# A change to a kernel

A Trainium2 kernel in raw Bass. Each change is traced through the code before it is run; then its result is given, and at the end why.

## The inputs

From the reference program:

~~~python
D_MODEL = 4096
BATCH = 1
SEQ = 256
DEPTH = 1
MIX_WIDTH = D_MODEL
BRANCH_WIDTH = MIX_WIDTH // 4
HEAD_DIM = 128
N_FOX_HEADS = BRANCH_WIDTH // HEAD_DIM
N_SB_HEADS = BRANCH_WIDTH // HEAD_DIM
SSM_GROUP = 16
N_SSM_GROUPS = BRANCH_WIDTH // SSM_GROUP
SSM_STATE = 64
LRU_BLOCKS = 16
LRU_BLOCK = BRANCH_WIDTH // LRU_BLOCKS
CONV_WIDTH = 4
LRU_C = 8.0
Q_BLOCK = 128
RMS_EPS = 1e-6
N_IN = 12 * BRANCH_WIDTH + N_FOX_HEADS
kernel_name = "hybrid_fox_sb_s5_rglru_parallel"
~~~

The reference program's inputs, by name, type and shape:

~~~text
x: float32 [1, 256, 4096]
g_pre: float32 [1, 4096]
w_in: float32 [1, 4096, 12296]
b_forget: float32 [1, 8]
ssm_a_re: float32 [1, 64, 64]
ssm_a_im: float32 [1, 64, 64]
ssm_log_dt: float32 [1, 64]
ssm_b_re: float32 [1, 64, 64, 16]
ssm_b_im: float32 [1, 64, 64, 16]
ssm_c_re: float32 [1, 64, 16, 64]
ssm_c_im: float32 [1, 64, 16, 64]
ssm_d: float32 [1, 1024]
w_glu: float32 [1, 1024, 1024]
b_glu: float32 [1, 1024]
conv_w: float32 [1, 4, 1024]
conv_b: float32 [1, 1024]
w_rgate: float32 [1, 16, 64, 64]
b_rgate: float32 [1, 1024]
w_igate: float32 [1, 16, 64, 64]
b_igate: float32 [1, 1024]
lru_lambda: float32 [1, 1024]
w_out: float32 [1, 4096, 4096]
g_post: float32 [1, 4096]
~~~

## The kernel

This version passes the check below. Parts that the changes do not touch are left out, as marked.

~~~python
import math
from contextlib import ExitStack
import concourse.bass as bass
from concourse import mybir
F32 = mybir.dt.float32
F32R = mybir.dt.float32r
BF16 = mybir.dt.bfloat16
ACT = mybir.ActivationFunctionType
ALU = mybir.AluOpType
AX = mybir.AxisListType
P = 128
D = 4096
# ... lines 13 to 19 left out
KC = 2
CH = NK // KC
CW = KC * BLK
RING = 4
LEAD = RING - 1
# ... lines 25 to 34 left out
LRU_C = 8.0
ROUND = 1.5 * 2.0 ** 23
TWO_PI = 6.283185
PI_1 = 6.28125
PI_2 = 0.0019350051879882812
PI_3 = 2.0 * math.pi - 6.28125 - 0.0019350051879882812
NEG = -1.0e30
SSM0, LRU0, FOX0, SB0, KEY0 = 0, FT, 2 * FT, 3 * FT, 4 * FT
PC = {}
_at = 0
for _name, _n in (("g_pre", NK), ("a_re", 32), ("a_im", 32), ("log_dt", 32), ("b_forget", TT * FT),
                  ("ssm_d", FT), ("lam", FT), ("lru", FT * 9)):
    PC[_name] = (_at, _at + _n)
    _at += _n
# ... lines 49 to 55 stand in the diff
B11, B22, T1, B21, T3, T2, T4 = range(S_OPS)
RAW_SLOT = {B11: 0, B22: 3, T1: 2, B21: 1, T3: 0, T2: 3, T4: 1}
RAW_LAST = {0: T3, 1: T4, 2: T1, 3: T2}
RAW_ORDER = (2, 0, 3, 1)
def both(t):
    return tuple((n, 2 * t + c) for n in range(2) for c in range(2))
def lower_first(t):
    return tuple((n, 2 * t + c) for n in (1, 0) for c in range(2))
def one_column(n, c):
    return tuple((n, c + i) for i in range(RING))
# ... lines 66 to 73 stand in the diff
PAIR_OF = [p for p, pair in enumerate(GROUPS) for _ in pair]
N_GROUPS = len(KIND)
GROUP0 = [PAIR_OF.index(p) for p in range(N_PAIRS)]
OP0 = [sum(S_OPS if isinstance(kind, int) else RING for kind in KIND[:n]) for n in range(N_GROUPS + 1)]
N_OPS = OP0[N_GROUPS]
SEVENS = [n for n in range(N_GROUPS) if isinstance(KIND[n], int)]
LAST_SEVEN = [max(n for n in SEVENS if PAIR_OF[n] == p) for p in range(N_PAIRS)]
OPS0 = B_OUT * CH + GLU_CH
RAW0 = OPS0 // RING
RING5_AT = 2 * RING
SLOT_AT_END = (N_OPS - RING5_AT + RING) % PAIR_RING
OUT_LAST = N_OUT_BLOCKS - 1
OWN_SUMS = ((1, 0), (0, 0), (0, 1), (1, 1))
EARLY_WEIGHS = (0, 1, 2, 4, 5, 6)
OWN_SUMS_LAST = ((0, 0), (0, 1), (1, 0), (1, 1))
def op_place(m):
    n = max(g for g in range(N_GROUPS) if OP0[g] <= m)
    return n, m - OP0[n]
def column_end(p, n):
    ends = [OP0[g] + i + 1 for g in range(N_GROUPS) if PAIR_OF[g] == p and not isinstance(KIND[g], int)
            for i, (column, _) in enumerate(KIND[g]) if column == n]
    return max(ends) if p < N_PAIRS - 1 else N_OPS + len([1 for column, _ in TAIL if column == 0])
def half_of(g):
    return 0 if g == 0 else (g + 1) % 2
def before_in_half(g):
    return g - 1 if g == 1 else g - 2
def raw_count(g):
    return 1 if g == 0 else (g - 1) // 2 + 2 if half_of(g) == 0 else g // 2
def raw_last_op(g, j):
    return OP0[g] + (RAW_LAST[j] if isinstance(KIND[g], int) else j)
def raw_slot(g, i):
    return RAW_SLOT[i] if isinstance(KIND[g], int) else i
def hybrid_trunk(nc, x, par, bt, ct, wfg, wglu, wri, gpost, wall, out):
    ctx = ExitStack()
    with ctx:
        def sb(name, shape, dt=F32):
            return ctx.enter_context(nc.sbuf_tensor(name, shape, dt))
        def sem(name):
            return ctx.enter_context(nc.semaphore(name))
# ... lines 113 to 116 left out
        with nc.sbuf_tensor("br_r", [P, 6 * FT, T], F32R) as br_r:
            pass
        br = sb("br", [P, 6 * FT, T])
        with nc.sbuf_tensor("y_vals", [P, TT, 2 * BW], F32R) as y_vals:
            pass
        vals = sb("vals", [P, TT, 2 * BW])
        with nc.sbuf_tensor("w_hi_last", [P, CW], F32R) as cross_r:
            pass
        cross = sb("cross", [P, JB, T])
        with nc.sbuf_tensor("scr_r", [P, D + CW], F32R) as scr_r:
# ... lines 127 to 135 left out
        ident_b = sb("ident_b", [P, P], BF16)
        causal = sb("causal", [P, P], BF16)
        strict = sb("strict", [P, P], BF16)
        main = ctx.enter_context(nc.psum_tensor("main", [P, 4, BLK], F32))
        side = ctx.enter_context(nc.psum_tensor("side", [P, 4, BLK], F32))
        x_rows = br[:, 0:32, :].rearrange("p (a k) t -> p a (k t)", a=TT)
        mixed = br[:, 0:32, :].rearrange("p (a k) t -> p a (k t)", a=TT)
        g_rows = vals[:, :, :].rearrange("p a n -> p (a n)")
        w_hi_last, w_lo_last = cross_r[:, :], scr_r[:, D:D + CW]
        diag = cross[:, 0, 0:P]
        pe_banks = [main[:, 0, :], main[:, 1, :], side[:, 2, :]]
        PE_COLS = len(pe_banks) * BLK
        raw_two = [scr[:, 2048 + CW * j:2048 + CW * (j + 1)] for j in range(RING - 1)]
# ... lines 149 to 155 stand in the diff
        square_outs = [side[:, 0, :], side[:, 3, :]]
        ss_pair = small[:, 76:80]
        junk = later[:, :].bitcast(BF16)
        def split_slot(m):
            s = m % RING if m < RING5_AT else (m - RING5_AT + RING) % PAIR_RING
            if s == RING:
                return scr_r[:, 0:CW], scr_r[:, CW:2 * CW]
            return w_hi[:, s, :], w_lo[:, s, :]
        def slot_free(m):
            return OPS0 + m - (RING if m < RING5_AT else PAIR_RING) + 1
        def out_slot(c):
            return (SLOT_AT_END + c) % RING
        def out_slot_free(c):
            return OPS0 + N_OPS + c - (PAIR_RING if c < RING - SLOT_AT_END else RING) + 1
# ... lines 170 to 175 stand in the diff
        wf_raw = scr[:, 0:256].rearrange("p (k n) -> p k n", k=NK)
        wf_pad = scr[:, 1024:2048].rearrange("p (k n) -> p k n", k=NK)
        fl_sel = small[:, 64:64 + FT]
        u_sum = [vals[:, :, :].rearrange("p a (k t) -> p (a k) t", t=T), br[:, 32:48, :]]
        s5tmp = scr[:, 256:800].rearrange("p (n f) -> p n f", n=17)
        vflat = vals[:, :, :].rearrange("p a n -> p (a n)")
        s5_m1, s5_m2, s5_g = vflat[:, 0:512], vflat[:, 512:1024], vflat[:, 1024:1536]
        s5_h = [vflat[:, 1536:2048], vflat[:, 2048:2560], scr[:, 256:768], scr[:, 4400:4912]]
        s5_sin = [vflat[:, 2560:3072], vflat[:, 3072:3584]]
        s5_cos = [vflat[:, 3584:3840], vflat[:, 3840:4096]]
        s5_y = main[:, 3, 0:T]
        logits = side[:, 3, 0:T]
        rows = cross[:, :, :].rearrange("p j t -> p (j t)").rearrange("p (a n) -> p a n", a=TT)
# ... lines 189 to 234 left out
        x_in = [sem(f"x_in{n}") for n in range(D // BLK)]
        par_in, wf_in = sem("par_in"), sem("wf_in")
        raw_in = [sem(f"raw_in{n}") for n in range(RING)]
        hi_ready, lo_ready = sem("hi_ready"), sem("lo_ready")
        raw_half, hi_half, lo_half = sem("raw_half"), sem("hi_half"), sem("lo_half")
        w_used = sem("w_used")
        tm_done = sem("tm_done")
        bank_free = sem("bank_free")
        t_done, t_free = sem("t_done"), sem("t_free")
        squared, rms_act, rms_dve = sem("squared"), sem("rms_act"), sem("rms_dve")
        xt_done, u_hi, u_lo = sem("xt_done"), sem("u_hi"), sem("u_lo")
        consts, const_steps = sem("consts"), sem("const_steps")
        pa, pd = sem("pa"), sem("pd")
        wf_zero, wf_ready, u_ready = sem("wf_zero"), sem("wf_ready"), sem("u_ready")
        fl_mm, fl_act, fl_dve = sem("fl_mm"), sem("fl_act"), sem("fl_dve")
        bt_in, ct_in, p5_ready, su_ready = sem("bt_in"), sem("ct_in"), sem("p5_ready"), sem("su_ready")
        s5_ang, s5_frac, s5_trig, s5_cosd = sem("s5_ang"), sem("s5_frac"), sem("s5_trig"), sem("s5_cosd")
        s5_cq, s5_cprime = sem("s5_cq"), sem("s5_cprime")
        s5_bmm, s5_cmm, s5_dve, s5_done, side_free = (sem(n) for n in
                                                      ("s5_bmm", "s5_cmm", "s5_dve", "s5_done", "side_free"))
        gelu_done, wr_in = sem("gelu_done"), sem("wr_in")
        y_hi, y_lo = sem("y_hi"), sem("y_lo")
        lru_v, lru_mm, lru_act, lru_done = sem("lru_v"), sem("lru_mm"), sem("lru_act"), sem("lru_done")
        glu_act, glu_free, glu_sig, glu_applied = (sem(n) for n in ("glu_act", "glu_free", "glu_sig", "glu_applied"))
        lf_ready, qs_ready, vs_ready = sem("lf_ready"), sem("qs_ready"), sem("vs_ready")
        dec_mm, neg_f_out, neg_f_in, bias_copy, bias_ready, at_biased = (sem(n) for n in (
            "dec_mm", "neg_f_out", "neg_f_in", "bias_copy", "bias_ready", "at_biased"))
        at_scores, at_max, at_exp, at_inv, at_norm = (sem(n) for n in
                                                      ("at_scores", "at_max", "at_exp", "at_inv", "at_norm"))
        at_tr, at_ptd, at_out, at_o = sem("at_tr"), sem("at_ptd"), sem("at_out"), sem("at_o")
        sb_act, sb_dve = sem("sb_act"), sem("sb_dve")
        mix_hi, mix_lo = sem("mix_hi"), sem("mix_lo")
        comb_sum, comb_hi, comb_lo = sem("comb_sum"), sem("comb_hi"), sem("comb_lo")
        weighed = sem("weighed")
        raw_x = [sem(f"raw_x{n}") for n in range(RING)]
        t_sum, t1_in, p1_out, s_sum, c_sum = (sem(n) for n in ("t_sum", "t1_in", "p1_out", "s_sum", "c_sum"))
        g_in, xl_in = sem("g_in"), [sem("xl_in0"), sem("xl_in1")]
        o_sq, o_ss = sem("o_sq"), sem("o_ss")
        fin_act, fin_dve, fin_sum, stored = (sem(n) for n in ("fin_act", "fin_dve", "fin_sum", "stored"))
        fin_base, fin_diag, fin_pe, fin_row = (sem(n) for n in ("fin_base", "fin_diag", "fin_pe", "fin_row"))
        N_CONST = 8
        T_AT, S5_T_AT = 1, 4
        LAST = RING + 1
        FOX_AT, SB_AT = (T_AT, 6, 11), (T_AT, 7, 13)
# ... lines 279 to 285 stand in the diff
        TURN_AT, TRIG_AT = (CH - 2, 0, 3, 6), (0, 1, 4, 7)
        V_READ = B_G1 * TT
        IN_FREE = N_IN_BLOCKS * TT
        T_GATE = B_V
        block = ctx.enter_context(nc.Block())
        @block.sync
        def _(sp):
            def load_x(n):
                for a in range(TT):
                    sp.dma_start(x_rows[:, a, n * BLK:(n + 1) * BLK],
                                 x[a * P:(a + 1) * P, n * BLK:(n + 1) * BLK]).then_inc(x_in[n], 16)
            def load(b, c):
                sp.dma_start(w_raw[:, c % RING, :],
                             wall[bass.ds(b, 1), :, c * CW:(c + 1) * CW].rearrange("b p n -> (b p) n")
                             ).then_inc(raw_in[c % RING], 16)
            load_x(0)
            sp.dma_start(w_raw[:, 0, 0:BLK], wall[0, :, 0:BLK]).then_inc(raw_half, 16)
            sp.dma_start(w_raw[:, 0, BLK:CW], wall[0, :, BLK:CW]).then_inc(raw_in[0], 16)
# ... lines 304 to 314 left out
            def load_glu(f):
                sp.dma_start(w_raw[:, f % RING, :], wglu[f:f + 1, :, :].rearrange("f p n -> (f p) n")
                             ).then_inc(raw_in[f % RING], 16)
# ... lines 318 to 334 left out
            def load_group(g):
                seven = isinstance(KIND[g], int)
                for j in RAW_ORDER if seven else range(RING):
# ... lines 338 to 342 left out
                    n, c = (j // KC, 2 * KIND[g] + j % 2) if seven else KIND[g][j]
                    sp.dma_start(raw_at(g, j), wall[B_OUT + 2 * PAIR_OF[g] + n, :, c * CW:(c + 1) * CW]
                                 ).then_inc(raw_x[j] if half_of(g) else raw_in[j], 16)
            for g in range(1, N_GROUPS):
                load_group(g)
            for c, (n, k) in enumerate(TAIL):
# ... lines 349 to 352 left out
                sp.dma_start(w_raw[:, c % RING, :], wall[N_BLOCKS - 2 + n, :, k * CW:(k + 1) * CW]
                             ).then_inc(raw_in[c % RING], 16)
            for n, (a, lo, hi) in enumerate(pieces):
# ... lines 356 to 359 left out
        def _(pe):
            def chunk_tm(b, c, bank0, free, mixed_parts=False, past=0, slot0=0):
                pe.wait_ge(lo_ready, b * CH + (past + c + 1))
                if mixed_parts:
                    pe.wait_ge(mix_lo, KC * (c + 1))
                s = (slot0 + c) % RING
                for a in range(TT):
                    if c == 0:
                        free(a)
                    for kk in range(KC):
                        k = KC * c + kk
# ... lines 371 to 378 left out
            def first_chunk():
                for k in range(KC):
# ... lines 381 to 425 left out
            for c in range(CH):
                for k in range(max(KC * c + 2, 4), min(KC * c + 4, NK)):
# ... lines 428 to 430 left out
                else:
                    pe.wait_ge(u_lo, KC * (c + 1))
# ... lines 433 to 502 left out
            def v_block(i):
                for c in range(CH):
# ... lines 505 to 510 left out
                    for a, at in enumerate(LRU_AT):
# ... lines 512 to 549 left out
            def scores(h):
                pe.wait_ge(qs_ready, h + 1)
                key = br[:, KEY0 + h, :]
# ... lines 553 to 593 left out
            def pair_product(m, parts, bank, first, last):
                pe.wait_ge(lo_ready, OPS0 + m + 1)
                hi, lo = split_slot(m)
                for kk in range(KC):
# ... lines 598 to 601 left out
                    mm = pe.matmul(bank, u_l, wh, start=False, stop=(last and kk == KC - 1))
                return mm
            def mixed_parts(k0, a):
                return lambda kk: (acts[:, k0 + kk, a * P:(a + 1) * P], acts[:, k0 + kk, T + a * P:T + (a + 1) * P])
            def comb_parts(t, j):
                both = comb(t, j)
                return lambda kk: (both[:, kk, 0:P], both[:, kk, P:2 * P])
            def seven_set(g):
                m, p, t = OP0[g], PAIR_OF[g], KIND[g]
                k0 = 2 * KC * t
                first, last = g == min(n for n in SEVENS if PAIR_OF[n] == p), g == LAST_SEVEN[p]
                border = p > 0 and g == GROUP0[p]
                if p == 0:
                    pe.wait_ge(mix_lo, k0 + 2 * KC)
# ... lines 616 to 622 stand in the diff
                pair_product(m + B22, comb_parts(t, 3), P3_BANK, border, False).then_inc(w_used, 1)
                if border:
                    pe.wait_ge(s_sum, 4 * p)
                pair_product(m + T1, comb_parts(t, 0), P5_BANK, first, last).then_inc(w_used, 1)
                if border:
                    pe.wait_ge(c_sum, 4 * p - 2)
                pair_product(m + B21, mixed_parts(k0 + KC, 0), P2_BANK, border, False).then_inc(w_used, 1)
                pair_product(m + T3, comb_parts(t, 2), P7_BANK, first, last).then_inc(w_used, 1)
                pair_product(m + T2, comb_parts(t, 1), P6_BANK, first, last).then_inc(w_used, 1)
                if border:
                    pe.wait_ge(c_sum, 4 * p - 1)
                pair_product(m + T4, mixed_parts(k0 + KC, 1), P4_BANK, border, False).then_inc(w_used, 1)
            def plain_group(g):
                p = PAIR_OF[g]
                for i, (n, c) in enumerate(KIND[g]):
                    m = OP0[g] + i
# ... lines 639 to 644 left out
                    if p == 0:
                        pe.wait_ge(mix_lo, KC * (c + 1))
# ... lines 647 to 651 left out
                    pair_product(m, mixed_parts(KC * c, 0), top, fresh, last)
                    if fresh and n == 0:
                        pe.wait_ge(bank_free, IN_FREE)
                    first_low = fresh or (p > 0 and g == GROUP0[p] + 1 and (n, i) == (1, KC))
                    if first_low and p > 0:
                        pe.wait_ge(c_sum, 4 * p)
                    pair_product(m, mixed_parts(KC * c, 1), low, first_low, last).then_inc(w_used, 1)
            def tail_product(c, bank, a, last):
                pe.wait_ge(lo_ready, OPS0 + N_OPS + c + 1)
                s = out_slot(c)
                for kk in range(KC):
                    k = KC * TAIL[c][1] + kk
# ... lines 664 to 669 left out
                    mm = pe.matmul(bank, u_l, wh, start=False, stop=(last and kk == KC - 1))
                return mm
            def tail():
                for c in range(N_TAIL - LAST):
                    n = TAIL[c][0]
                    top, low = (P3_BANK, X22_BANK) if n else (P2_BANK, P4_BANK)
                    tail_product(c, top, 0, c == KC - 1)
                    tail_product(c, low, 1, c == KC - 1).then_inc(w_used, 1)
# ... lines 678 to 681 left out
            def last_rows():
                cols = lambda ap, n: ap[:, n * BLK:(n + 1) * BLK]
                pe.wait_ge(xl_in[1], 16 * FT)
                pe.wait_ge(s_sum, 4 * N_PAIRS)
                pe.wait_ge(c_sum, 4 * N_PAIRS - TT)
                for n, bank in enumerate(pe_banks):
                    pe.matmul(bank, ident[:, :], cols(x_late[1], n), start=True, stop=False)
                pe.wait_ge(fin_diag, 1)
                for n, bank in enumerate(pe_banks):
                    pe.matmul(bank, diag, cols(mixed[:, 1, :], n), start=False, stop=True).then_inc(fin_pe, 1)
            for g in range(N_GROUPS):
                if g in SEVENS:
# ... lines 694 to 697 left out
            last_rows()
        @block.scalar
        def _(act):
            def high(b, c):
                act.wait_ge(raw_in[c % RING], b * (16 * CH // RING) + 16 * (c // RING + 1))
                if not (isinstance(b, int) and b * CH + c < RING):
                    act.wait_ge(w_used, b * CH + (c - RING + 1))
                act.activation(w_hi[:, c % RING, :], w_raw[:, c % RING, :], ACT.Copy).then_inc(hi_ready, 1)
            def high_pair(m):
                g, i = op_place(m)
                j = raw_slot(g, i)
                if m == RING5_AT:
                    act.wait_ge(at_o, 2 * FT)
                if g in SEVENS and i in (T1, T2, T3, T4):
                    sums = SEVENS.index(g)
                    if i == T1:
                        act.wait_ge(t1_in, 16 * (sums + 1))
                    else:
                        act.wait_ge(t_sum, 3 * sums + {T2: 1, T3: 2, T4: 3}[i])
                else:
                    act.wait_ge(raw_x[j] if half_of(g) else raw_in[j],
                                16 * (raw_count(g) if half_of(g) else RAW0 + raw_count(g)))
                act.wait_ge(w_used, slot_free(m))
                act.activation(split_slot(m)[0], raw_at(g, j), ACT.Copy).then_inc(hi_ready, 1)
            def high_out(c):
                act.wait_ge(raw_in[c % RING], 16 * (RAW0 + raw_count(N_GROUPS - 1) + c // RING + 1))
                if c < N_TAIL - 1:
                    act.wait_ge(w_used, out_slot_free(c))
                    act.activation(w_hi[:, out_slot(c), :], w_raw[:, c % RING, :],
                                   ACT.Copy).then_inc(hi_ready, 1)
                else:
                    act.activation(w_hi_last, w_raw[:, c % RING, :], ACT.Copy).then_inc(hi_ready, 1)
            def take_rows(b, place, func, scale, past=0):
# ... lines 731 to 736 left out
            def take_turned(n):
                act.wait_ge(t_done, n + 1)
                act.activation(br[:, bass.ds(n * JB, JB), :], turned, ACT.Copy).then_inc(t_free, 1)
# ... lines 740 to 742 left out
            act.activation(small[:, 145:146], small[:, 144:145], ACT.Copy)
# ... lines 744 to 750 left out
            def take_high(k):
                act.wait_ge(xt_done, k + 1)
                act.activation(acts[:, k, 0:T], side[:, k % 4, 0:T], ACT.Copy,
# ... lines 754 to 756 left out
            for k in range(4):
                take_high(k)
                if k == 1:
                    act.wait_ge(raw_half, 16)
                    act.activation(w_hi[:, 0, 0:BLK], w_raw[:, 0, 0:BLK], ACT.Copy).then_inc(hi_half, 1)
                    act.wait_ge(raw_in[0], 16)
                    act.activation(w_hi[:, 0, BLK:CW], w_raw[:, 0, BLK:CW], ACT.Copy).then_inc(hi_ready, 1)
# ... lines 764 to 766 left out
            for c in range(CH):
                for k in range(max(KC * c + 2, 4), min(KC * c + 4, NK)):
# ... lines 769 to 776 left out
                if c == CH - 1:
                    act.wait_ge(rms_dve, 8)
                    take_rows(0, in_rows, ACT.Copy, rstd)
# ... lines 780 to 784 left out
            def turns(f, j):
                act.wait_ge(p5_ready, f + 1)
                turn = s5_now[:, j:j + 1]
                act.activation(s5_a, steps_t, ACT.Copy, scale=turn).then_inc(s5_ang, 1)
                act.activation(s5_k, steps_t, ACT.Copy, scale=turn, bias=ROUND).then_inc(s5_ang, 1)
                act.wait_ge(s5_ang, f * (3 * SJ) + 3 * j + 2)
                act.activation(s5_k, s5_k, ACT.Copy, bias=-ROUND).then_inc(s5_ang, 1)
            act.wait_ge(wf_ready, 1)
            load_inputs(0)
            def src_block(i):
                for c in range(CH):
                    high(i, c + LEAD)
# ... lines 797 to 810 left out
                    if c == FL_AT[1] and i == FL_BLOCK:
                        act.wait_ge(fl_mm, 1)
                        act.activation(fl_rows, logits, ACT.Copy).then_inc(fl_act, 1)
# ... lines 814 to 820 left out
                    if c == FL_AT[7] and i == FL_BLOCK:
                        act.wait_ge(dec_mm, 1)
                        act.activation(neg_f[:, :], side[0:FT, 1, 0:T], ACT.Copy, scale=-1.0).then_inc(side_free, 1)
                        act.wait_ge(side_free, 1)
                        act.dma_start(neg_rows, neg_f[:, :]).then_inc(neg_f_out, 16)
                    if c == CH - 1:
                        take_rows(i, in_rows, ACT.Copy, rstd)
# ... lines 828 to 830 left out
            def s5_block(i):
# ... lines 832 to 842 left out
                for c in range(CH):
                    if c == TRIG_AT[0]:
                        tables(0)
                    high(i + B_QK, c + LEAD)
# ... lines 847 to 860 left out
                    if c == CH - 1:
                        take_rows(i + B_QK, in_rows, ACT.Copy, rstd_qk)
# ... lines 863 to 865 left out
            def v_block(i):
                past = 0 if isinstance(i, int) and i == 0 else GLU_CH
                for c in range(CH):
                    high(i + B_V, past + c + LEAD)
                    if c == S5_T_AT + 1 and isinstance(i, int) and i == 0:
                        take_turned(B_V - 1)
                    if c == 2 and isinstance(i, int) and i == 0:
                        act.wait_ge(side_free, FT + 1)
                        act.activation(br[:, SSM0:SSM0 + FT, :], br[:, SSM0:SSM0 + FT, :],
                                       ACT.Gelu_apprx_tanh).then_inc(gelu_done, 1)
                    if c in Y_AT and isinstance(i, int) and i == 0:
                        k, group = y_groups[Y_AT.index(c)]
                        act.wait_ge(gelu_done, 1)
                        act.activation(group[:, :, 0:T], br[:, SSM0 + k:SSM0 + k + group.shape[1], :],
                                       ACT.Copy).then_inc(y_hi, 1)
# ... lines 881 to 885 left out
                    for a, at in enumerate(LRU_AT):
# ... lines 887 to 906 left out
                    if c == CH - 1:
                        take_rows(i + B_V, lambda a: vals[:, a, bass.ds(i * BLK, BLK)], ACT.Copy, rstd, past)
# ... lines 909 to 913 left out
            for f in range(GLU_CH):
                high(GLU_B, f + LEAD)
# ... lines 916 to 925 left out
            def copy_weights(h):
                act.wait_ge(at_tr, h + 1)
                act.activation(at_pt, side[:, 1, 0:3 * P], ACT.Copy).then_inc(at_ptd, 1)
# ... lines 929 to 931 left out
            def fox_block(i):
                for c in range(CH):
                    high(i + B_G1, GLU_CH + c + LEAD)
# ... lines 935 to 942 left out
                            act.activation(at_p[:, P:3 * P], at_e[:, P:3 * P], ACT.Exp, bias=row_max[:, 1:2],
                                           accum_out=row_sum[:, 1:2]).then_inc(at_exp, 1)
                    if c == CH - 2:
                        act.activation(small[:, 146:147], later[:, 0:1], ACT.Silu)
                    if c == CH - 1:
                        take_gate(i + B_G1)
            fox_block(0)
            with act.Fori(1, B_G2 - B_G1) as i:
                fox_block(i)
            def mix_high(c):
                for k in range(KC * c, KC * (c + 1)):
                    act.wait_ge(t_free, T_GATE + k // JB + 1)
                    act.activation(acts[:, k, 0:T], br[:, k, :], ACT.Copy).then_inc(mix_hi, 1)
# ... lines 956 to 963 stand in the diff
                    if isinstance(i, int) and c in MIX_AT:
                        act.wait_ge(w_used, (B_OUT - 1) * CH + GLU_CH + MIX_AT.index(c) + 1)
                        mix_high(MIX_AT.index(c))
                    for a in range(2):
                        h = i * 2 + (FT + a)
                        if c == SB_AT[a] + 1:
                            act.wait_ge(at_biased, h + 1)
                            act.activation(at_e, side[:, 0, 0:3 * P], ACT.Abs).then_inc(sb_act, 1)
                            act.wait_ge(sb_act, i * 6 + 3 * a + 1)
                            act.activation(at_e, at_e, ACT.Exp, scale=-1.0).then_inc(sb_act, 1)
                            act.wait_ge(sb_act, i * 6 + 3 * a + 2)
                            act.activation(at_e, at_e, ACT.Ln, bias=1.0).then_inc(sb_act, 1)
                        if c == SB_AT[a] + 3:
# ... lines 977 to 993 left out
            def first_product_out(p):
                act.wait_ge(w_used, OPS0 + OP0[LAST_SEVEN[p]] + B11 + 1)
                n1 = 2 * p
                act.activation(mixed[:, 0, n1 * BLK:(n1 + 1) * BLK], P1_BANK, ACT.Copy).then_inc(p1_out, 1)
            def pair_squares(p):
                if p:
                    act.wait_ge(o_ss, 2 * p)
                for n_sum, (n, a) in enumerate(OWN_SUMS):
                    q = 2 * (1 - n) + a
                    act.wait_ge(c_sum, 4 * p + n_sum + 1)
# ... lines 1004 to 1008 left out
            def last_pair_squares():
                p = N_PAIRS - 1
                act.wait_ge(o_ss, 2 * p)
                for a in range(TT):
                    act.wait_ge(c_sum, 4 * p + OWN_SUMS_LAST.index((0, a)) + 1)
                    act.wait_ge(o_sq, 4 * p + a)
                    act.activation(junk, mixed[:, a, 2 * p * BLK:(2 * p + 1) * BLK], ACT.Square,
                                   accum_out=ss_pair[:, a:a + 1]).then_inc(o_sq, 1)
            for m in range(LEAD, N_OPS):
                g, i = op_place(m)
                p = PAIR_OF[g]
                high_pair(m)
                if p == 0 and MIX_LATE + LEAD <= m < MIX_LATE + LEAD + CH - len(MIX_AT):
# ... lines 1022 to 1029 stand in the diff
                    first_product_out(p)
                if p == N_PAIRS - 1 and g == LAST_SEVEN[p] and i < RING:
                    act.wait_ge(w_used, OPS0 + OP0[g - 1])
                    late_weights(2 * i)
                    late_weights(2 * i + 1)
            for c in range(N_TAIL):
                high_out(c)
                if c < RING:
                    act.wait_ge(w_used, OPS0 + OP0[N_GROUPS - 1])
                    late_load(0, 2 * c)
                    late_load(0, 2 * c + 1)
                else:
                    act.wait_ge(w_used, OPS0 + N_OPS)
                    late_load(1, 2 * (c - RING))
# ... lines 1044 to 1048 left out
            for a in range(TT):
                act.wait_ge(c_sum, 4 * N_PAIRS - TT + a + 1)
# ... lines 1051 to 1058 left out
            act.activation(diag, ident[:, :], ACT.Copy, scale=rstd[:, 1:2]).then_inc(fin_diag, 1)
            for n, bank in enumerate(pe_banks):
                cols = slice(n * BLK, (n + 1) * BLK)
                act.wait_ge(fin_pe, n + 1)
                act.activation(mixed[:, 1, cols], bank, ACT.Copy).then_inc(fin_row, 1)
# ... lines 1064 to 1066 left out
        def _(dve):
# ... lines 1068 to 1200 left out
            for c in range(CH):
                for k in range(max(KC * c + 2, 4), min(KC * c + 4, NK)):
# ... lines 1203 to 1211 left out
            def take_source(f):
                dve.tensor_scalar(s5_u, br[:, SSM0 + f, :], 1.0, None, ALU.mult).then_inc(su_ready, 1)
# ... lines 1214 to 1231 left out
            def src_block(i):
                for c in range(CH):
                    low(i, c + LEAD)
# ... lines 1235 to 1261 left out
            both = lambda ap: ap.unsqueeze(1).to_broadcast([P, 2, T])
            def add_source(f):
                dve.wait_ge(s5_cmm, f + 1)
                y = br[:, SSM0 + f, :] if isinstance(f, int) else br[:, bass.ds(f + SSM0, 1), :].rearrange(
# ... lines 1266 to 1268 left out
            def s5_block(i):
                for c in range(CH):
                    low(i + B_QK, c + LEAD)
                    if c == 0 and not (isinstance(i, int) and i == 0):
                        add_source(i - 1)
                    if c // 3 < SJ:
# ... lines 1275 to 1278 left out
                        if part == 0:
# ... lines 1280 to 1283 left out
                            dve.tensor_tensor(wide(s5_m1), wide(bu), both(cos), ALU.mult).then_inc(s5_dve, 1)
# ... lines 1285 to 1296 left out
                        if part == 2:
                            dve.wait_ge(s5_dve, done + 5)
                            dve.tensor_tensor(wide(s5_m1), wide(s5_g), both(cos), ALU.mult).then_inc(s5_dve, 1)
# ... lines 1300 to 1313 left out
            def v_block(i):
                past = 0 if isinstance(i, int) and i == 0 else GLU_CH
                for c in range(CH):
                    low(i + B_V, past + c + LEAD)
                    if c == 0 and isinstance(i, int) and i == 0:
                        add_source(FT - 1)
                    if c in Y_AT and isinstance(i, int) and i == 0:
# ... lines 1321 to 1323 left out
                        dve.tensor_tensor(group[:, :, T:2 * T], br[:, SSM0 + k:SSM0 + k + group.shape[1], :],
# ... lines 1325 to 1327 left out
                    if c == 3 and isinstance(i, int) and i == 1:
                        dve.wait_ge(glu_sig, 1)
                        dve.tensor_tensor(br[:, SSM0:SSM0 + FT, :], br[:, SSM0:SSM0 + FT, :], glu_z,
                                          ALU.mult).then_inc(glu_applied, 1)
                    for a, at in enumerate(LRU_AT):
                        f, done = i * 2 + a, i * 18 + 9 * a
                        now = lambda n: lru_now[:, n:n + 1]
                        if c == at:
                            dve.wait_ge(lo_ready, (i + B_V) * CH + (past + at + LEAD + 1))
                            dve.tensor_scalar(lru_now, lru_par[:, f, :], 1.0, None, ALU.mult).then_inc(lru_v, 1)
                            dve.tensor_scalar(lru_x, br[:, LRU0 + f, :], 1.0, None, ALU.mult).then_inc(lru_v, 1)
# ... lines 1339 to 1349 left out
                        if c == at + 6:
# ... lines 1351 to 1355 left out
                            dve.tensor_tensor_scan(br[:, LRU0 + f, :], lru_a, lru_x, 0.0, ALU.mult,
# ... lines 1357 to 1362 left out
            for f in range(GLU_CH):
                low(GLU_B, f + LEAD)
# ... lines 1365 to 1369 left out
            def apply_gate(g):
                dve.wait_ge(t_done, g + (T_GATE + 1))
                tiles = br[:, bass.ds(g * JB, JB), :]
                dve.tensor_tensor(tiles, tiles, turned, ALU.mult).then_inc(t_free, 1)
            def head_out(h):
                dve.wait_ge(at_out, h + 1)
                dve.tensor_scalar(br[:, FOX0 + h, :], side[:, 2, 0:T], 1.0, None, ALU.mult).then_inc(at_o, 1)
            two = lambda ap: ap.rearrange("p (s t) -> p s t", t=P)
            masked = two(side[:, 0, 0:3 * P])[:, ::2, :]
            def fox_block(i):
                for c in range(CH):
                    low(i + B_G1, GLU_CH + c + LEAD)
# ... lines 1382 to 1401 left out
                        apply_gate(i - 1)
                    if c == T_AT + 2 and not isinstance(i, int):
                        head_out(i * 2 - 1)
                    if c == FOX_AT[2] + 1:
                        head_out(i * 2)
            fox_block(0)
            with dve.Fori(1, B_G2 - B_G1) as i:
                fox_block(i)
            def mix_low(c):
                for k in range(KC * c, KC * (c + 1)):
                    dve.wait_ge(mix_hi, k + 1)
                    dve.tensor_tensor(acts[:, k, T:2 * T], br[:, k, :], acts[:, k, 0:T].bitcast(F32),
                                      ALU.subtract).then_inc(mix_lo, 1)
            def make_combs(n):
# ... lines 1416 to 1422 stand in the diff
                if n:
                    dve.wait_ge(comb_lo, done)
                dve.tensor_tensor(into(0), part(k1, 1), part(k2, 1), ALU.subtract).then_inc(comb_sum, 1)
                dve.tensor_tensor(into(2), part(k1, 0), part(k1, 1), ALU.subtract).then_inc(comb_sum, 1)
                dve.wait_ge(comb_sum, done + 1)
                dve.tensor_tensor(into(1), into(0), part(k1, 0), ALU.subtract).then_inc(comb_sum, 1)
                dve.wait_ge(comb_sum, done + 3)
                dve.tensor_tensor(into(3), part(k2, 0), into(1), ALU.add).then_inc(comb_sum, 1)
            def comb_low(n):
                t = COMB_SETS[n]
# ... lines 1433 to 1439 stand in the diff
                    low(i + B_G2, GLU_CH + c + LEAD)
                    if c == T_AT + 1:
                        apply_gate(i + (B_G2 - B_G1 - 1))
                    if isinstance(i, int) and c in MIX_AT:
                        mix_low(MIX_AT.index(c))
                    for a in range(2):
                        h, done = i * 2 + (FT + a), i * 8 + 4 * a
                        if c == SB_AT[a] + 1:
                            dve.wait_ge(at_scores, h + 1)
                            dve.tensor_tensor(masked, masked, strict[:, :].unsqueeze(1).to_broadcast([P, 2, P]),
                                              ALU.add).then_inc(at_biased, 1)
                        if c == SB_AT[a] + 2:
                            dve.wait_ge(sb_act, i * 6 + 3 * a + 3)
# ... lines 1453 to 1468 left out
                sb_block(i)
            sb_block(B_OUT - B_G2 - 1)
            def low_pair(m, before_sum=None):
                g, i = op_place(m)
                j = raw_slot(g, i)
                hi, lo = split_slot(m)
                dve.wait_ge(hi_ready, OPS0 + m + 1)
                dve.wait_ge(w_used, slot_free(m))
                dve.tensor_tensor(lo, raw_at(g, j), hi.bitcast(F32), ALU.subtract).then_inc(lo_ready, 1)
                if before_sum is not None:
                    own_sum(*before_sum)
                if g not in SEVENS:
                    return
                b11, b21, b12, b22 = (raw_at(g, n) for n in range(RING))
                sums = SEVENS.index(g)
                if i == B22:
                    dve.wait_ge(t1_in, 16 * (sums + 1))
                    dve.wait_ge(lo_ready, OPS0 + m + 1)
                    dve.tensor_tensor(b22, b22, b12, ALU.add).then_inc(t_sum, 1)
                    dve.wait_ge(t_sum, 3 * sums + 1)
                    dve.tensor_tensor(b11, b22, b11, ALU.subtract).then_inc(t_sum, 1)
                if i == B21:
                    dve.wait_ge(t_sum, 3 * sums + 1)
                    dve.wait_ge(lo_ready, OPS0 + m + 1)
                    dve.tensor_tensor(b21, b21, b22, ALU.add).then_inc(t_sum, 1)
            def low_out(c):
                dve.wait_ge(hi_ready, OPS0 + N_OPS + c + 1)
                if c < N_TAIL - 1:
                    dve.wait_ge(w_used, out_slot_free(c))
                    s = out_slot(c)
                    dve.tensor_tensor(w_lo[:, s, :], w_raw[:, c % RING, :], w_hi[:, s, :].bitcast(F32),
                                      ALU.subtract).then_inc(lo_ready, 1)
                else:
# ... lines 1502 to 1505 left out
            def shared_sums(p):
                c11, c12, c21, c22 = (mixed[:, a, pair_cols(p, n)] for a in range(TT) for n in range(2))
                dve.wait_ge(w_used, OPS0 + OP0[LAST_SEVEN[p]] + S_OPS)
                dve.wait_ge(p1_out, p + 1)
                dve.tensor_tensor(c21, P6_BANK, c11, ALU.add).then_inc(s_sum, 1)
                dve.wait_ge(s_sum, 4 * p + 1)
                dve.tensor_tensor(c12, P5_BANK, c21, ALU.subtract).then_inc(s_sum, 1)
                dve.wait_ge(s_sum, 4 * p + 2)
                dve.tensor_tensor(c21, P7_BANK, c21, ALU.add).then_inc(s_sum, 1)
                dve.wait_ge(s_sum, 4 * p + 3)
                dve.tensor_tensor(c22, P5_BANK, c21, ALU.subtract).then_inc(s_sum, 1)
            def own_sum(p, n, a):
                bank = ((P2_BANK, P4_BANK), (P3_BANK, X22_BANK))[n][a]
                dve.wait_ge(w_used, OPS0 + column_end(p, n))
                dve.wait_ge(s_sum, 4 * p + 4)
                part = mixed[:, a, pair_cols(p, n)]
                dve.tensor_tensor(part, bank, part, ALU.add).then_inc(c_sum, 1)
            def last_sum(a):
                part = mixed[:, a, pair_cols(N_PAIRS - 1, 1)]
                dve.wait_ge(tm_done, N_IN_BLOCKS * (TT - 1) + a + 1)
                dve.tensor_tensor(part, last_banks[a], part, ALU.add).then_inc(c_sum, 1)
            def add_squares(p):
                for q in range(2 if p < N_PAIRS - 1 else 1):
                    dve.wait_ge(o_sq, 4 * p + (4 if p < N_PAIRS - 1 else 2))
# ... lines 1530 to 1541 left out
            for m in range(LEAD, N_OPS):
                g, i = op_place(m)
                p = PAIR_OF[g]
                border = p > 0 and g == GROUP0[p]
                if border and i == B22:
                    own_sum(p - 1, 1, 0)
                low_pair(m, (p - 1, 0, 0) if border and i == B21 else None)
                if border and i == T3:
                    own_sum(p - 1, 0, 1)
                if border and i == T2:
                    own_sum(p - 1, 1, 1)
                if m == T_AT + 1 + LEAD:
                    head_out(2 * FT - 1)
                    dve.wait_ge(at_o, 2 * FT)
                    apply_gate(B_OUT - B_G1 - 1)
                if p == 0 and MIX_LATE + LEAD <= m < MIX_LATE + LEAD + CH - len(MIX_AT):
                    mix_low(m - MIX_LATE - LEAD + len(MIX_AT))
                if m in COMB_AT:
# ... lines 1560 to 1569 stand in the diff
                    weigh(EARLY_WEIGHS[i])
                if m + 1 == OP0[GROUP0[p] + len(GROUPS[p])] and p < N_PAIRS - 1:
                    shared_sums(p)
            for c in range(N_TAIL):
                low_out(c)
                if c == 0:
                    shared_sums(N_PAIRS - 1)
                if c in (2, 3):
                    weigh(EARLY_WEIGHS[RING + c - 2])
                if c == 5:
                    own_sum(N_PAIRS - 1, 0, 0)
                    own_sum(N_PAIRS - 1, 0, 1)
            add_squares(N_PAIRS - 1)
            weigh(3)
# ... lines 1584 to 1631 left out
        def _(pool):
# ... lines 1633 to 1657 left out
            with pool.Fori(0, B_V - B_QK) as i:
# ... lines 1659 to 1664 left out
                def output_factors():
# ... lines 1666 to 1669 left out
                    for n, (part, factor) in enumerate(((c_re, 2), (c_im, 4), (c_re, 4), (c_im, 3))):
# ... lines 1671 to 1678 left out
            def fetch_queries(h):
                pool.wait_ge(glu_applied, 1)
                pool.wait_ge(t_free, T_GATE)
                pool.tensor_copy(at_q, br[:, FOX0 + h, :]).then_inc(qs_ready, 1)
# ... lines 1683 to 1699 left out
            pool.wait_ge(at_out, 1)
            fetch_values(1)
            with pool.Fori(1, FT // 2) as i:
                for a in range(2):
                    h = i * 2 + a
                    pool.wait_ge(at_scores, h)
                    fetch_queries(h)
                    pool.wait_ge(at_max, h - 1)
                    make_bias(h, a)
                    pool.wait_ge(at_out, h)
                    fetch_values(h)
            with pool.Fori(FT, 2 * FT) as h:
                pool.wait_ge(at_scores, h)
                fetch_queries(h)
# ... lines 1714 to 1720 stand in the diff
def _lay_out(v):
    import numpy as np
    f32 = np.float32
    sizes = [BW] * 4 + [FT] + [BW] * 8
    at = np.cumsum([0] + sizes)
    names = ["fq", "fk", "fv", "fg", "fl", "sq", "sk", "sv", "sg", "su", "ug", "lx", "lg"]
    where = {n: int(a) for n, a in zip(names, at)}
    w_in, w_out = v["w_in"][0], v["w_out"][0]
    wall = np.empty((N_BLOCKS, P, NK, BLK), f32)
    order = ["su", "lx", "fq", "sq", "fk", "sk", "fv", "sv", "ug", "lg", "fg", "sg"]
    for n, name in enumerate(order):
        for half in range(BW // BLK):
            a = where[name] + half * BLK
            wall[n * (BW // BLK) + half] = w_in[:, a:a + BLK].reshape(NK, P, BLK).transpose(1, 0, 2)
    rows = np.concatenate([w_out[2 * BW:4 * BW], w_out[0:2 * BW]], axis=0)
    for n in range(N_OUT_BLOCKS):
# ... lines 1737 to 1758 left out
    for r, (b, c) in enumerate((("ssm_b_re", "ssm_c_re"), ("ssm_b_im", "ssm_c_im"))):
# ... lines 1760 to 1769 left out
    for r, name in enumerate(("w_rgate", "w_igate")):
# ... lines 1771 to 1789 left out
~~~

## The check

Each version is built for the chip and then run in the instruction-level simulator with its race detector on. The run must end, and the outputs must be finite and agree with the reference within bounds. A version can fail by a data race, a semaphore race, a deadlock, NaN or inf, wrong values, a read of memory that it has not written, or a refusal by the build. The simulator fills memory that was never written with NaN and refuses most reads of bytes that still belong to an earlier tile.

## Change 1, to the kernel above

~~~diff
--- before.py
+++ after.py
@@ -49,7 +49,10 @@
 NPAR = _at
 TAP0, CONV_B, B_R, B_I, LOG_A, B_GLU = 0, 4, 5, 6, 7, 8
 N_PAIRS = N_OUT_BLOCKS // 2
-COMB_SETS = (4, 6, 0, 2)
+COMB_SETS = (4, 6, 0, 2, 3)
+COMB_SCRATCH = (0, 0, 0, 1, 2)
+OVER_SOURCE = 3
+OVER_ROWS = (12, 14, 28, 30)
 COMB_PLACE = (0, 2, 4, 6)
 PAIR_RING = RING + 1
 S_OPS = 7
@@ -66,8 +69,9 @@
 FULL = (0, both(1), 2, both(3), 4, both(5), 6, lower_first(7))
 GROUPS = ((one_column(0, 0), ((0, 4), (0, 5), (1, 0), (1, 1)), one_column(1, 2), both(3),
            4, both(5), 6, lower_first(7)),
-          FULL, FULL,
-          (0, both(1), 2, both(3), 4, one_column(0, 10)))
+          FULL,
+          (0, both(1), 2, 3, both(5), 4, 6, lower_first(7)),
+          (0, both(1), 2, 3, 4, one_column(0, 10)))
 TAIL = ((0, 14), (0, 15)) + tuple((1, c) for c in range(10, CH))
 N_TAIL = len(TAIL)
 KIND = [kind for pair in GROUPS for kind in pair]
@@ -149,7 +153,8 @@
         raw_two.append(cross[:, :, :].rearrange("p j t -> p (j t)"))
         comb_r = [y_vals[:, :, :].rearrange("p a (m n) -> p (a m) n", n=T), br_r[:, 32:48, :]]
         comb_sums = [vals[:, 1, 0:1024].rearrange("p (j k n) -> p j k n", j=4, k=KC),
-                     br[:, 28:32, :].rearrange("p j (k n) -> p j k n", k=KC)]
+                     br[:, 28:32, :].rearrange("p j (k n) -> p j k n", k=KC),
+                     br[:, 20:24, :].rearrange("p j (k n) -> p j k n", k=KC)]
         P1_BANK, P3_BANK, P5_BANK, P2_BANK = main[:, 2, :], main[:, 3, :], side[:, 2, :], main[:, 0, :]
         P7_BANK, P6_BANK, P4_BANK, X22_BANK = side[:, 3, :], side[:, 0, :], main[:, 1, :], side[:, 1, :]
         last_banks = [P3_BANK, X22_BANK]
@@ -170,6 +175,8 @@
         def raw_at(g, j):
             return raw_two[j] if half_of(g) else w_raw[:, j, :]
         def comb(t, j):
+            if t == OVER_SOURCE:
+                return br_r[:, OVER_ROWS[j]:OVER_ROWS[j] + KC, :]
             n = (COMB_PLACE.index(t) * 4 + j) * KC
             return comb_r[n // 16][:, n % 16:n % 16 + KC, :]
         x_late = [br[:, 32:48, :].rearrange("p k t -> p (k t)"), scr[:, 0:D]]
@@ -279,7 +286,7 @@
         LRU_AT = (1, 8)
         MIX_AT, MIX_LATE = (4, 5, 6, 7, 10, 11, 12, 13, 15), 3
         PAR_BLOCK = 2
-        COMB_AT, COMB_LATE = {4 + LEAD: 0, 7 + LEAD: 1, 10 + LEAD: 2}, OP0[5]
+        COMB_AT = {4 + LEAD: 0, 7 + LEAD: 1, 10 + LEAD: 2, OP0[5]: 3, OP0[GROUP0[1] + 3] + 1: 4}
         FL_AT, FL_BLOCK = (2, 3, 4, 5, 6, 8, 10, 11), 2
         SPLIT = [2, 3, 4, 5, 6] + [c + LEAD for c in range(5, CH + 1)]
         Y_AT = (9, 11, 13)
@@ -616,7 +623,7 @@
                 if border:
                     pe.wait_ge(p1_out, p)
                 pair_product(m + B11, mixed_parts(k0, 0), P1_BANK, first, last).then_inc(w_used, 1)
-                if p < 2:
+                if p < N_PAIRS - 1:
                     pe.wait_ge(comb_lo, 4 * COMB_SETS.index(t) + 4)
                 if border:
                     pe.wait_ge(c_sum, 4 * p - 3)
@@ -956,8 +963,8 @@
             def comb_high(n):
                 t = COMB_SETS[n]
                 for q, j in enumerate((0, 2, 1, 3)):
-                    act.wait_ge(comb_sum, 4 * n + q + 1)
-                    act.activation(comb(t, j)[:, :, 0:P], comb_sums[n // 3][:, j, :, :], ACT.Copy).then_inc(comb_hi, 1)
+                    act.wait_ge(comb_sum, 4 * n + (4 if t == OVER_SOURCE else q + 1))
+                    act.activation(comb(t, j)[:, :, 0:P], comb_sums[COMB_SCRATCH[n]][:, j, :, :], ACT.Copy).then_inc(comb_hi, 1)
             def sb_block(i):
                 for c in range(CH):
                     high(i + B_G2, GLU_CH + c + LEAD)
@@ -1022,8 +1029,6 @@
                     mix_high(m - MIX_LATE - LEAD + len(MIX_AT))
                 if m - 1 in COMB_AT:
                     comb_high(COMB_AT[m - 1])
-                if m - 1 == COMB_LATE:
-                    comb_high(3)
                 if p > 0 and m == OP0[GROUP0[p] + 1]:
                     pair_squares(p - 1)
                 if m == OP0[LAST_SEVEN[p] + 1] + 1:
@@ -1416,7 +1421,7 @@
                 t = COMB_SETS[n]
                 k1, k2 = 2 * KC * t, 2 * KC * t + KC
                 part = lambda k, a: br[:, k:k + KC, a * P:(a + 1) * P]
-                into = lambda j: comb_sums[n // 3][:, j, :, :]
+                into = lambda j: comb_sums[COMB_SCRATCH[n]][:, j, :, :]
                 done = 4 * n
                 dve.wait_ge(at_o, 2 * FT)
                 dve.wait_ge(t_free, T_GATE + k2 // JB + 1)
@@ -1433,7 +1438,7 @@
                 dve.wait_ge(comb_sum, 4 * n + 4)
                 for q, j in enumerate((0, 2, 1, 3)):
                     dve.wait_ge(comb_hi, 4 * n + q + 1)
-                    dve.tensor_tensor(comb(t, j)[:, :, P:2 * P], comb_sums[n // 3][:, j, :, :],
+                    dve.tensor_tensor(comb(t, j)[:, :, P:2 * P], comb_sums[COMB_SCRATCH[n]][:, j, :, :],
                                       comb(t, j)[:, :, 0:P].bitcast(F32), ALU.subtract).then_inc(comb_lo, 1)
             def sb_block(i):
                 for c in range(CH):
@@ -1560,10 +1565,6 @@
                     make_combs(COMB_AT[m])
                 if m - 2 in COMB_AT:
                     comb_low(COMB_AT[m - 2])
-                if m == COMB_LATE:
-                    make_combs(3)
-                if m - 2 == COMB_LATE:
-                    comb_low(3)
                 if p > 0 and m == OP0[GROUP0[p] + 3] + 1:
                     add_squares(p - 1)
                 if p == N_PAIRS - 1 and g == N_GROUPS - 1:
@@ -1714,7 +1715,8 @@
                 pool.wait_ge(at_out, h)
                 fetch_values(h)
             for g in SEVENS:
-                pool.wait_ge(raw_x[2], 16 * raw_count(g))
+                pool.wait_ge(raw_x[2] if half_of(g) else raw_in[2],
+                             16 * (raw_count(g) if half_of(g) else RAW0 + raw_count(g)))
                 c = 2 * KIND[g]
                 pool.dma_start(raw_at(g, 2), wall[B_OUT + 2 * PAIR_OF[g], :, c * CW:(c + 1) * CW],
                                accum_op=ALU.add).then_inc(t1_in, 16)
~~~

### Trace

1. Hunks in order.
 - `COMB_SETS` gains t=3 as set 4. New `COMB_SCRATCH`, `OVER_SOURCE`, `OVER_ROWS`, of which `OVER_ROWS` names rows of `br`.
 - `GROUPS`: in pairs 2 and 3 chunk pair 3 becomes a seven-product set. Pair 2 also swaps the order of `both(5)` and 4.
 - `comb_sums[2]` is `br[:, 20:24, :]`.
 - `comb(3, j)` is `br_r` rows 12, 14, 28, 30, two rows each.
 - `COMB_AT` absorbs set 3 and adds set 4.
 - PE waits `comb_lo` for p < 3.
 - `comb_high`, `make_combs` and `comb_low` use the new scratch index. `comb_high` waits for all four sums on t=3.
 - The `COMB_LATE` calls on scalar and vector go.
 - Pool waits `raw_in[2]` for sevens in half 0, then accumulates into `raw_at(g, 2)` and increments `t1_in`.

2. Numbers. CH=16, KC=2, RING=4, four pairs. Pair 0 has 38 ops and pair 1 has 44. Pair 2 grows from 44 to 47 and pair 3 from 33 to 36. `N_OPS` goes from 159 to 165 and `N_GROUPS` stays 30. Pair bases are groups 0, 8, 16, 24. Sevens are now 4, 6, 8, 10, 12, 14, 16, 18, 19, 21, 22, 24, 26, 27, 28. Pair 2 covers t = 0, 1, 2, 3, 5, 4, 6, 7. Pair 3 covers 0 to 4, then column 0 chunks 10 to 13, and `TAIL` gives the rest. No chunk is lost.

3. Does the changed `N_OPS` break the tail slots? `SLOT_AT_END` = (165 - 8 + 4) % 5 = 1, before 0. The last ops 160 to 164 sit in slots 1, 2, 3, 4, 0. c=0,1,2 take slots 1,2,3, last used by 160, 161, 162, which is N_OPS + c - 5. c=3 takes slot 0, used by 164 = N_OPS + 3 - 4. c=4 takes slot 1, used by c=0. `out_slot_free` gives exactly these numbers. Closed.

4. Is set 4's source intact when `make_combs(4)` runs? `OP0[11]` is 38+7+4+7 = 56, so it runs at m=57. It reads rows 12 to 15. `mixed` places pair p in rows 4p to 4p+3 and 16+4p to 19+4p. Rows 12 to 15 belong to pair 3, written much later. `mix_low` ended at m=12, and it waited on `mix_hi`, so the `acts` copies are finished. Closed.

5. Is scratch 20:24 free? Those are pair 1's lower rows. `shared_sums(1)` writes them at the end of pair 1, m=81. `comb_low(4)` runs at m=59 on the same engine and waits `comb_hi`, so scalar's reads are finished too. Closed.

6. Does the over-source write destroy a needed value? Scalar waits `comb_sum` 20, when all sums from rows 12 to 15 exist. Rows 28 to 31 held set 3's scratch. `make_combs(4)` begins with `dve.wait_ge(comb_lo, done)`, done=16, so set 3 is consumed. Vector writes columns P:2P after `comb_sum` 20 and `comb_hi`. Closed.

7. Could pair 3's output overwrite `comb(3, j)` early? `first_product_out(3)` writes rows 12 and 13 after `OPS0 + OP0[28] + 1`. Group 27, the last t=3 user, precedes it on PE, whose matmuls complete in order. `shared_sums(3)` is later still. Closed. PE's first use is group 19, guarded by `comb_lo` 20, and pair 3 follows on the same engine.

8. Deadlock at m=57 to 59? Scalar's `comb_high(4)` at m=58 needs vector's m=57, which needs `hi_ready` for 57, already issued. Vector's m=59 needs `hi_ready` 59, issued after `comb_high(4)`. No cycle. `late_weights` waits `OP0[27]`; groups 24 and 26, the users of t=0 and t=2 in `vals`, are before it. Set 3 keeps its former times, m=23, 24, 25.

9. Raw counts in half 0. g=19: `raw_count` = 9+2 = 11; g=21: 12; g=27: 15; the last, g=29: 16. Half 0 groups are 0, 1, 3, ..., 29, sixteen in all, so the tail base fits. Pool's wait for g=19 is 16*(RAW0+11), matching scalar's form. The lines of `load_group` that wait for a free raw slot are left out; `before_in_half` and `raw_last_op` give the evident rule, g-2's last op on slot j.

10. `t1_in` is one semaphore for all accumulating DMAs. Waits are `act.wait_ge(t1_in, 16 * (sums + 1))` and `dve.wait_ge(t1_in, 16 * (sums + 1))`. Can two of these DMAs be in flight at once? Before the change every seven was an even group in half 1. The load of g+2's slot 2 needed `lo_ready` of g's T1, which followed both engines' `t1_in` waits. Each increment was therefore ordered behind the previous wait.

11. Now g=18 (sums 7) uses `raw_two[2]` and g=19 (sums 8) uses `w_raw[:, 2, :]`. Pool, for g=18, waits `raw_x[2]` and issues a DMA that adds 16. Pool then waits only `raw_in[2]` for g=19. That load goes by g=17's slot 2, op `OP0[17] + 2`. g=17 is plain, and its `high_pair` and `low_pair` wait on no `t1_in` for g=18. The first wait for 16*8 = 128 on vector is at op `OP0[18] + 1`, later than `OP0[17] + 2`.

12. So is anything left that orders g=18's accumulate, or its wait for 128, before g=19's increments? Pool issues both on one queue, but the Trainium skill's DMA page states that same-engine order is not completion order. It warns that with two DMAs in flight on one semaphore the later one's partial increments can satisfy the earlier wait. `t1_in` stands at 112 before g=18. Increments from g=18's and g=19's 16 engines can together make 128 while slot 2 of g=18 is still incomplete. The ordering of step 10 is gone, so the suspicion does not close.

13. Other neighbours: 21 and 22 are adjacent, as are 26, 27, 28. For g=22 the raw load depends on g=20, plain, again before g=21's `t1_in` wait. For g=27 the load follows g=25, before g=26's wait. For g=28 the slot follows g=26's T1, while g=27's accumulate is unguarded. The fault repeats.

14. Data consequence: at the wait for 128, vector may read `b12` mid-accumulate, which would also be a data race. The semaphore ambiguity is the cause and exists by ordering alone, even if normal timing usually finishes g=18 first. The algebra holds: combinations and weight sums carry matching signs for t=3, and the accumulating DMA stays on Pool (SWDGE) as the skill's DMA page requires.

15. Weighing: the over-source storage, the odd-half counts and the tail ring close. The one open fault is the shared `t1_in` with consecutive sevens in opposite halves, whose wait can be met by a different DMA's increments. The forecast is that the race detector reports a semaphore race, first around groups 18 and 19. The remaining doubt is whether the detector takes two DMAs on Pool's queue as ordered.

Verdict before the run: it fails with a semaphore race (chance of passing: 17 in 100).

### Result

The version failed with a semaphore race.

~~~text
SemaphoreRace: Pool (I-10818) increments semaphore 198:t1_in from 128 to 144 and is not ordered after Activation (I-7531)'s wait for it >= 128, which can be met by Pool (I-10816) (incremented it to 128) and also by this update: on hardware the wait may pass after either.
~~~

## Trying a fix

Steps 11 and 12 found it: Activation's wait on `t1_in` for 128 belongs to g=18, and the Pool increment to 144 to g=19. The same pattern recurs at 21/22 and 26 to 28. Each raw half needs its own semaphore and count.

~~~diff
--- before.py
+++ after.py
@@ -106,4 +106,6 @@
 def raw_last_op(g, j):
     return OP0[g] + (RAW_LAST[j] if isinstance(KIND[g], int) else j)
+def t1_count(g):
+    return len([n for n in SEVENS if n <= g and half_of(n) == half_of(g)])
 def raw_slot(g, i):
     return RAW_SLOT[i] if isinstance(KIND[g], int) else i
@@ -276,4 +278,6 @@
         raw_x = [sem(f"raw_x{n}") for n in range(RING)]
         t_sum, t1_in, p1_out, s_sum, c_sum = (sem(n) for n in ("t_sum", "t1_in", "p1_out", "s_sum", "c_sum"))
+        t1_half0 = sem("t1_half0")
+        t1_of = lambda g: t1_in if half_of(g) else t1_half0
         g_in, xl_in = sem("g_in"), [sem("xl_in0"), sem("xl_in1")]
         o_sq, o_ss = sem("o_sq"), sem("o_ss")
@@ -719,5 +723,5 @@
                     sums = SEVENS.index(g)
                     if i == T1:
-                        act.wait_ge(t1_in, 16 * (sums + 1))
+                        act.wait_ge(t1_of(g), 16 * t1_count(g))
                     else:
                         act.wait_ge(t_sum, 3 * sums + {T2: 1, T3: 2, T4: 3}[i])
@@ -1488,5 +1492,5 @@
                 sums = SEVENS.index(g)
                 if i == B22:
-                    dve.wait_ge(t1_in, 16 * (sums + 1))
+                    dve.wait_ge(t1_of(g), 16 * t1_count(g))
                     dve.wait_ge(lo_ready, OPS0 + m + 1)
                     dve.tensor_tensor(b22, b22, b12, ALU.add).then_inc(t_sum, 1)
@@ -1720,5 +1724,5 @@
                 c = 2 * KIND[g]
                 pool.dma_start(raw_at(g, 2), wall[B_OUT + 2 * PAIR_OF[g], :, c * CW:(c + 1) * CW],
-                               accum_op=ALU.add).then_inc(t1_in, 16)
+                               accum_op=ALU.add).then_inc(t1_of(g), 16)
 def _lay_out(v):
     import numpy as np
~~~

Within one half, the next accumulate follows a slot 2 load that likely waits for the previous T1's `lo_ready`, hence for both engines' waits. `t1_in` ends at 16*12 and `t1_half0` at 16*3, together the 15 sevens; g=18 keeps 128 and g=19 waits for 16. One more semaphore is needed. The remaining risk is a left-out line that uses `t1_in`, or a second fault in the odd-half sevens' loads or the new storage. Chance of passing: 84 in 100.

The patched version passed the check.

The run confirms that two counts remove the reported race and that no second fault shows in the check; it was not run on a chip. The patch cures the fault, adding no wait: it spends one more semaphore and gives up no overlap. "Each raw half needs its own semaphore" overstates it: any split that keeps neighbouring sevens apart would do. The forecast's slot 2 order is a guess at left-out lines of `load_group`.

## Why change 1 failed

The rule comes from the DMA page of the Trainium skill: with two DMAs in flight on one semaphore, the later one's increments can fill the count that a wait meant for the earlier one. On a semaphore that only DMAs raise, an increment that a wait did not count is safe only when it is ordered after that wait, or after the increments that the wait counted.

In the kernel before the change all sevens were even groups in one half, so the next seven's slot 2 load likely followed the previous seven's T1, and with it both waits.

A chip could be harmed (not run): SWDGE engines post +1 independently, so early increments of group 19 can make 128 while part of group 18's slot is unaccumulated.

The trace in hindsight. The forecast before the first run was right, by the true cause. Steps 11 and 12 decided it. The counts of steps 2 to 4 and 9 hold when recounted: `N_OPS` 165, `SLOT_AT_END` 1, `OP0[11]` 56, `raw_count(19)` 11.

Steps 9 to 13 rest on the left-out waits of `load_group`. Step 14's claim that signs match for t=3 is supported by the patched version, which keeps that set.

The result settles step 15's doubt for this pair: the detector does not take the increments of these two DMAs on Pool's queue as ordered. The repeats in step 13 were not named by the message; the patched version counts 21 apart from 22, and 27 apart from 26 and 28. It keeps the new storage and passed, which agrees with steps 4 to 7.

To carry over. When a change lets work that used one buffer half alternate between two, check each DMA semaphore shared across the halves: the next DMA's increments must be ordered after the wait for the previous DMA, or after the increments that this wait counts; otherwise the two DMAs need separate semaphores or a wait for the total of both.
